# A change to a kernel

A Trainium2 kernel in Tile. Each change is traced through the code before it is run; then its result is given, and at the end why.

## The inputs

From the reference program:

~~~python
D_MODEL = 1024
BATCH = 1
SEQ = 512
DEPTH = 1
HEAD_DIM = 64
A_HEADS = 6
A_BRANCHES = ((128, 1), (512, 4), (2048, 16))
B_HEADS = 4
B_KEY_DIM = 32
B_VAL_DIM = 64
B_GATE_RANK = 16
B_GATE_TAU = 16.0
B_CHUNK = 16
C_HEADS = 6
C_BLOCK = 256
C_TOPK = 3
C_QCHUNK = 16
REL_BUCKETS = 32
REL_MAX_DIST = 2048
D_FF = 4 * D_MODEL
EPS = 1e-6
NEG_INF = -1e30
A_WIDTH = A_HEADS * HEAD_DIM
B_QK = B_HEADS * B_KEY_DIM
B_WIDTH = B_HEADS * B_VAL_DIM
C_WIDTH = C_HEADS * HEAD_DIM
MIX_WIDTH = A_WIDTH + B_WIDTH + C_WIDTH
IN_SIZES = (A_WIDTH, A_WIDTH, A_WIDTH, B_QK, B_QK, B_WIDTH, B_WIDTH, B_GATE_RANK, C_WIDTH, C_WIDTH, C_WIDTH)
IN_WIDTH = sum(IN_SIZES)
kernel_name = "hybrid_dilated_gla_moba_block"
_drawn_inputs = setup_inputs
def setup_inputs(seed: int = 0) -> dict:
    key = jax.random.key(seed)
    ks = jax.random.split(key, 14)
    f32 = jnp.float32
    nrm = lambda k, shape, s: (jax.random.normal(k, shape, f32) * s)
    return {
        "x": nrm(ks[0], (BATCH, SEQ, D_MODEL), 1.0),
        "norm1_w": 1.0 + nrm(ks[1], (DEPTH, D_MODEL), 0.02),
        "w_in": nrm(ks[2], (DEPTH, D_MODEL, IN_WIDTH), D_MODEL ** -0.5),
        "gla_w_a2": nrm(ks[3], (DEPTH, B_GATE_RANK, B_QK), B_GATE_RANK ** -0.5),
        "gla_b_a": nrm(ks[4], (DEPTH, B_QK), 0.1),
        "gla_norm_w": 1.0 + nrm(ks[5], (DEPTH, B_WIDTH), 0.02),
        "w_out": nrm(ks[6], (DEPTH, MIX_WIDTH, D_MODEL), MIX_WIDTH ** -0.5),
        "norm2_w": 1.0 + nrm(ks[7], (DEPTH, D_MODEL), 0.02),
        "w_ff1": nrm(ks[8], (DEPTH, D_MODEL, D_FF), D_MODEL ** -0.5),
        "w_ff2": nrm(ks[9], (DEPTH, D_FF, D_MODEL), D_FF ** -0.5),
        "rel_bias": nrm(ks[10], (REL_BUCKETS, A_HEADS + C_HEADS), 0.2),
        "final_norm_w": 1.0 + nrm(ks[11], (D_MODEL,), 0.02),
    }
def setup_inputs(seed=0):
    import zlib
    import numpy as np
    out = dict(_drawn_inputs(seed))
    spreads = {}
    factors = {'norm1_w': 3.58,
     'gla_b_a': 4.015,
     'gla_norm_w': 8.0,
     'norm2_w': 10.307,
     'final_norm_w': 8.026,
     'rel_bias': 3.944}
    for name, (base, spread) in spreads.items():
        noise = np.random.default_rng([zlib.crc32(name.encode()), seed]).standard_normal(out[name].shape)
        drawn = base * np.exp(spread * noise) if base else spread * noise
        out[name] = __import__('jax').numpy.asarray(drawn.astype(out[name].dtype))
    for name, factor in factors.items():
        out[name] = (out[name] * factor).astype(out[name].dtype)
    return out
~~~

## The kernel

This version passes the check below. Parts that the changes do not touch are left out, as marked.

~~~python
import math
from contextlib import ExitStack
import numpy as np
import concourse.bass as bass
import concourse.tile as tile
from concourse import mybir
from concourse._compat import with_exitstack
F32 = mybir.dt.float32
F32R = mybir.dt.float32r
I32 = mybir.dt.int32
AF = mybir.ActivationFunctionType
OP = mybir.AluOpType
AX = mybir.AxisListType
S = 512
D = 1024
KT = D // 128
NT = S // 128
NB = S // 128
EPS = 1e-6
BIG = 1e30
LEVELS = (64, 32, 16, 8, 4, 2, 1)
KBS = ((2,), (1, 3), (0,))
KO = (0, 1, 2, 5, 3, 4, 6, 7)
TAU = 1.0 / 16.0
LC, LT, LW, LN, WARM = 1.0, 0.5, 1.0, 0.0, 9
BIGS, SLOTS, WPAIRS, SCRATCH = 28, 32, 5, 4096
NC = 5
NH = 4
def part_name(ap):
    name = ap.tensor.name
    return f"{name}:{ap.offset // 512 % 4}" if name[:2] in ("xh", "xl") else name
class Op:
    def __init__(self, eng, method, args, kw):
        self.eng, self.method, self.args, self.kw = eng, method, args, kw
        self.out = args[0]
        self.part = 128 if method == "dma_start" else args[0].shape[0]
        outs = [args[0]]
        inner = [a for a in list(args[1:]) + [v for k, v in kw.items() if k != "accum_out"] if isinstance(a, bass.AP)]
        if kw.get("accum_out") is not None:
            outs.append(kw["accum_out"])
        if method == "tensor_tensor_reduce":
            outs.append(inner.pop())
        self.outs = [part_name(o) for o in outs]
        self.ins = [part_name(a) for a in inner]
        n = 1
        for c in args[0].shape[1:]:
            n *= c
        if eng == "tensor":
            wide, long = inner[-1].dtype == F32, max(n, 250) / 2400
            if method != "matmul":
                self.cost = 0.109
            elif wide and inner[-1].shape[0] == 32:
                self.cost = 0.061
            elif wide:
                self.cost = 0.002 + max(n / 600 / (1 + (args[0].shape[0] == 64)), 0.21)
            else:
                self.cost = 0.0135 + long
        elif eng == "scalar":
            few = sum(a.shape[-1] == 1 and n > 4 for a in inner) + ("accum_out" in kw)
            self.cost = 0.09 + n / 1200 + 0.093 * few
        elif eng == "vector":
            many = method in ("tensor_scalar", "tensor_copy") and all(a.space == bass.MemoryType.SB for a in inner)
            rate = 0.52 if many else 6.25 if method == "reciprocal" else 1.04
            if method == "tensor_reduce":
                n = 512
            rate = 2.1 if method == "tensor_tensor_scan" or method == "copy_predicated" and args[0].shape[-1] < 4 else rate
            self.cost = 0.075 + n * rate / 1000 + 0.06 * sum(a.shape[-1] == 1 and n > 4 for a in inner)
        elif eng == "gpsimd":
            self.cost = 0.15 + n * (0.9 if method == "memset" else 2.1) / 1000
        if method == "dma_start":
            self.cost = 0.06
            self.size = 4 * n * args[0].shape[0]
class Engine:
    def __init__(self, name):
        self.name = name
    def __getattr__(self, method):
        return lambda *args, **kw: Op(self.name, method, args, kw)
class Any:
    def __init__(self, *ops, late=None):
        self.ops = ops
        self.late = late or {}
PE, ACT, DVE, POOL, SP = (Engine(n) for n in ("tensor", "scalar", "vector", "gpsimd", "sync"))
class Plan:
    LAT = 0.12
    def __init__(self, nc, resources):
        self.nc = nc
        self.part = dict(scalar=128, vector=128)
        self.clock = dict(tensor=0.0, scalar=0.0, vector=0.0, gpsimd=0.0, sync=0.0, dge=0.0, dma=0.0)
        self.ready = {}
        self.done = {}
        self.free = {k: [0.0] * n for k, n in resources.items()}
        self.streams = []
        self.now = 0.0
    def spawn(self, gen, prio=0):
        self.streams.append(dict(gen=gen, prio=prio, item=None, at=self.now, sent=None, n=len(self.streams)))
    def fire(self, key, t=None):
        self.done[key] = self.now if t is None else t
    def give(self, res):
        self.free[res].append(self.now)
    def start(self, op, at):
        shift = 0.12 * (op.eng in self.part and min(op.part, self.part[op.eng]) < 128)
        return max([self.clock[op.eng] + shift, at] + [self.ready.get(n, 0.0) for n in op.ins])
    def issue(self, op, at):
# ... lines 104 to 115 left out
    def best(self, st):
        def end(o):
            return self.start(o, st["at"]) + o.cost + st["item"].late.get(o.eng, 0.0)
        return min(st["item"].ops, key=end) if isinstance(st["item"], Any) else st["item"]
    def run(self):
        while self.streams:
            cand, moved = None, False
            for st in list(self.streams):
                while True:
# ... lines 125 to 150 left out
                    first = o[0] if isinstance(o, list) else o
                    t = max(self.start(x, st["at"]) for x in (o if isinstance(o, list) else [o]))
                    if cand is None or (t, st["prio"], st["n"]) < cand[:3]:
                        cand = (t, st["prio"], st["n"], st, o)
                    break
            if cand is None:
# ... lines 157 to 162 left out
            end = 0.0
            for x in o if isinstance(o, list) else [o]:
                end = max(end, self.issue(x, t))
            st["item"], st["sent"] = None, end
@with_exitstack
def hybrid_block_kernel(ctx: ExitStack, tc: tile.TileContext, x0_d, xT_d, x_d, w0_d, wv_d, wqk_d, w1_d, w2_d,
                        ba_d, wa2_d, gw_d, nw2_d, fw_d, rb_d, oh_d, cst_d, lm_d, out_d):
    nc = tc.nc
    consts = ctx.enter_context(tc.tile_pool(name="consts", bufs=1))
    wp = ctx.enter_context(tc.tile_pool(name="wp", bufs=BIGS))
    sp = ctx.enter_context(tc.tile_pool(name="sp", bufs=1))
    dr = ctx.enter_context(tc.tile_pool(name="dr", bufs=1, space=bass.MemoryType.DRAM))
    ps = ctx.enter_context(tc.tile_pool(name="ps", bufs=2, space=bass.MemoryType.PSUM))
    ctx.enter_context(tc.manual_schedule())
    BANKS = dict(mm=2, s=2, pt=2, o=1, g=1)
    plan = Plan(nc, dict(BANKS, raw=3, w=WPAIRS, big=BIGS, raw2=8, part=5, lev=4, cnt=1, few=1))
    spawn, fire, give = plan.spawn, plan.fire, plan.give
    late = dict(copy=LC, tt=LT)
    def slot(name, dt=F32, shape=(128, 512)):
        return sp.tile(list(shape), dt, name=name, tag="slot", bufs=SLOTS)
    def big(name, dt=F32, shape=(128, 1024)):
        return wp.tile(list(shape), dt, name=name, tag="big", bufs=BIGS)
    def quarters(name, dt):
        return sp.tile([128, 4, 512], dt, name=name, tag="four", bufs=4)
    def small(name, shape):
        return sp.tile(list(shape), F32, name=name, tag="small_" + "_".join(map(str, shape)), bufs=16 if shape[1] <= 2 else 3)
    def bank(tag, name):
        return ps.tile([128, 512], F32, name=name, tag=tag, bufs=BANKS[tag])
    def f32(ap):
        return ap.bitcast(F32)
    def copy(out, src):
        return Any(ACT.activation(out, src, AF.Copy), DVE.tensor_copy(out, src), late=dict(vector=late["copy"]))
    def tt(out, a, b, op, dve=None):
        return Any(DVE.tensor_tensor(out, a, b, op=op), POOL.tensor_tensor(out, a, b, op=op),
                   late=dict(vector=late["tt"] if dve is None else dve))
    nw = consts.tile([128, 2, KT], F32)
    cst = consts.tile([128, 1028], F32)
# ... lines 200 to 204 left out
    lmask = consts.tile([128, len(LEVELS), 64], I32)
    rb = consts.tile([128, 128], F32R)
    rbx = consts.tile([128, 12], F32)
    bav = consts.tile([128, 1], F32)
    wa2 = consts.tile([128, 128], F32R)
    wax = consts.tile([128, 128], F32)
    gw = consts.tile([128, 256], F32)
    ones = consts.tile([128, 128], F32R)
    eps = consts.tile([128, 1], F32)
    rstd = consts.tile([128, NT], F32)
    nrstd = consts.tile([128, NT], F32)
    oneh = [slot("oneh", F32R, (128, 320)) for _ in range(2)]
    alT = slot("alT", F32R)
    alr = slot("alr", shape=(128, NT, 3, 32))
    x0n = big("x0n")
    plan.free["big"].pop()
    xT = [None] + [slot("xT") for _ in range(KT - 1)]
    tab = dr.tile([12, 640], F32, name="tab")
    R, Rn8, ssx = slot("R"), slot("Rn8"), slot("ssx")
    xh, xl = ([t[:, k] for t in (quarters(n, F32R), quarters(n, F32R)) for k in range(4)] for n in ("xh", "xl"))
    w0 = []
    pieces = []
    loaded = {}
    raws = {}
    def piece(key, src, n=1024):
        pieces.append((key, src, n))
    def fetch():
        for key, src, n in pieces[1:]:
            if key[0] == "x":
                yield SP.dma_start(xT[key[1]], src)
                fire(("x", key[1]))
                continue
            if key[0] == "x3":
                yield ("wait", "values" if key[2] else ("v", 1, 0))
                x3[key[1:]] = slot("x3")
                yield SP.dma_start(x3[key[1:]], src)
                continue
            yield ("take", "raw")
            yield ("take", "big")
            raw = raws[key] = big("wraw")
            yield SP.dma_start(raw[:, :n], src)
            fire(("raw", key))
    def parts(key, src, n=1024):
# ... lines 248 to 253 left out
        if key == ("0", 0):
            yield ("wait", "nw")
        yield (DVE.tensor_copy(hi[:, :n], src[:, :n]) if key == ("0", 0) else ACT.activation(hi[:, :n], src[:, :n], AF.Copy))
        fire(("wh", key))
        if key == ("0", 0):
            yield ("wait", ("xl", 0))
        yield DVE.tensor_tensor(lo[:, :n], src[:, :n], f32(hi[:, :n]), op=OP.subtract)
        fire(("w", key))
    def give_w():
        give("w")
        give("big")
        give("big")
    def cut():
        for key, src, n in pieces:
            if key[0] in ("x", "x3"):
                continue
            yield ("wait", ("raw", key))
            yield from parts(key, raws.pop(key), n)
            give("raw")
            give("big")
            if key[0] == "1" and (key[1] % 8 == 0 and key[1] or key[1] == 31):
                yield from cut2((key[1] + 7) // 8)
            if key == ("v", 1, 3):
                yield from cut2(0)
    quads = {}
    def fetch2():
        yield ("wait", ("raw", ("1", 5)))
        for c in range(1, NC):
            for q in ((0, 0), (1, 0), (1, 1), (0, 1)):
                for ip in range(2):
                    yield ("take", "raw2")
                    yield ("take", "big")
                    t = quads[c, q, ip] = big("w2raw")
                    yield SP.dma_start(t, w2_d[c, q[0], q[1], ip])
                fire(("quad", c, q))
            spawn(sums2(c), 4)
    def fetch0():
        yield ("wait", ("qk", 5))
        spawn(sums0(), 3)
        for q in ((0, 0), (1, 1), (0, 1), (1, 0)):
            quads[q] = []
            for ip in range(2):
                yield ("take", "big")
                quads[q].append(big("woraw"))
                yield SP.dma_start(quads[q][ip], w2_d[0, q[0], q[1], ip])
            fire(("quad", 0, q))
# ... lines 300 to 360 left out
    B = {}
    def products(c):
        if not c:
            return ((0, "X", True, ((0, 0),)), (4, "W", True, ((1, 1),)), (6, "W", False, ((1, 0),)), (2, "X", False, ((1, 0),)),
                    (3, "X", False, ((1, 1),)), (1, "Y", True, ((0, 0),)), (5, "X", False, ((0, 1),)))
        if c < NC - 1:
            return ((0, "X", True, ((0, 0),)), (1, "Y", True, ((0, 0),)), (2, "X", False, ((0, 1),)), (3, "Z", True, ((1, 1),)),
                    (4, "X", False, ((1, 1),)), (5, "Z", False, ((0, 1),)), (6, "X", False, ((1, 0),)))
        return ((0, "X", True, ((0, 0),)), (4, "W", True, ((1, 1),)), (1, "Y", True, ((0, 0),)), (6, "W", False, ((1, 0),)),
                (2, "X", False, ((1, 0),)), (3, "X", False, ((1, 1),)), (5, "X", False, ((0, 1),)))
# ... lines 371 to 406 left out
        yield ACT.activation(xh[k], xT[k], AF.Copy, scale=nw[:, 0, k:k + 1])
# ... lines 408 to 415 left out
        yield DVE.tensor_tensor(ssx, ssx, sq, op=OP.add)
        fire(("ssx", k))
    def newton(y, m, t):
        yield DVE.tensor_tensor(t, y, y, op=OP.mult)
        yield DVE.scalar_tensor_tensor(t, t, -0.5, m, op0=OP.mult, op1=OP.mult)
        yield DVE.scalar_tensor_tensor(y, t, 1.5, y, op0=OP.add, op1=OP.mult)
    def rsqrt(y, m, t):
        yield ACT.activation(y, m, AF.Ln)
        yield ACT.activation(y, y, AF.Exp, scale=-0.5)
        yield from newton(y, m, t)
    def load_small():
        yield ("wait", "zeros")
        for t, d in ((cst, cst_d), (rbx[:32], rb_d[:32]), (rb[64:67, :12], rb_d[32:]), (bav, ba_d), (wax[:16], wa2_d)):
            yield POOL.dma_start(t, d)
        for i in range(2):
            yield POOL.dma_start(oneh[i][:67], oh_d[:, i * 320:(i + 1) * 320])
        fire("consts")
        spawn(bias_table(oneh), 1)
        spawn(stacked(), 1)
        yield POOL.dma_start(lmask, lm_d)
        yield POOL.dma_start(gw, bass.AP(tensor=gw_d.tensor, offset=gw_d.offset, ap=[[0, 128], [1, 256]]))
# ... lines 437 to 458 left out
        yield DVE.tensor_tensor(dl, diag, f32(dh), op=OP.subtract)
# ... lines 460 to 463 left out
        yield [PE.matmul(rps, ones, d, start=(d is dh), stop=(d is dl)) for d in (dh, dl)]
# ... lines 465 to 471 left out
    def stacked():
        yield ACT.activation(rb[:32, :12], rbx[:32], AF.Copy)
        yield DVE.tensor_tensor(rb[32:64, :12], rbx[:32], f32(rb[:32, :12]), op=OP.subtract)
        yield ACT.activation(wa2[:16], wax[:16], AF.Copy)
        yield ACT.activation(wa2[32:48], wax[:16], AF.Copy)
        yield DVE.tensor_tensor(wa2[64:80], wax[:16], f32(wa2[:16]), op=OP.subtract)
        fire("stacked")
    def bias_table(oneh):
        yield ("wait", "b")
        for i in range(2):
            yield ("take", "go"[i])
            vt = bank("go"[i], "vt")
            yield PE.matmul(vt[:, :320], rb, oneh[i], start=True, stop=True)
            vals = slot("vals", shape=(12, 320))
            yield DVE.tensor_copy(vals, vt[:12, :320])
            give("go"[i])
            yield POOL.dma_start(tab[:, i * 320:(i + 1) * 320], vals)
        fire("tab")
    vB = [slot(f"vB{i}", shape=(128, 2, 256)) for i in range(2)]
    vS = {}
    st = {}
    G = []
    hs = [{} for _ in range(NC)]
    def halves(c, f):
        j, ip, i = f // 4, f // 2 % 2, f % 2
        if (j, ip) not in hs[c]:
            yield ("take", "big")
            hs[c][j, ip] = big("h", F32, (128, 2, 2, 256))
        return hs[c][j, ip][:, :, i]
    def split2(ap):
        return ap.rearrange("p (a b) -> p a b", a=2)
    def mix_out(k, src, res):
        f = KO.index(k)
        h = yield from halves(0, f)
        yield ACT.activation(h, split2(src), AF.Copy)
        give(res)
        fire(("h", 0, f))
# ... lines 509 to 513 left out
    def first():
        for k in range(KT):
            yield ("wait", ("xh", k) if k else "xh00")
            yield ("wait", ("wh", ("0", k)))
            wh, wl = loaded.pop(("0", k))
            for i, (xx, ww) in enumerate(((xh[k], wh), (xl[k], wh), (xh[k], wl))):
                if i:
                    yield ("wait", (("xl", k), ("w", ("0", k)))[i - 1])
                kw = dict(start=(k == 0 and i == 0), stop=(k == KT - 1 and i == 2))
                ops = ([PE.matmul(acc_v[t][:, :272], xx[:, t * 128:(t + 1) * 128], ww[:, :272], **kw) for t in range(NT)]
                       + [PE.matmul(acc_q, ww[:, 272:400], xx, **kw), PE.matmul(acc_k, ww[:, 400:528], xx, **kw)])
                if k + i == 0:
                    yield ops[:2]
                    yield ("wait", ("xh", 0))
                    ops = ops[2:]
                yield ops
# ... lines 530 to 533 left out
    def gla():
# ... lines 535 to 552 left out
        yield PE.matmul(zps, wa2, alT, start=True, stop=True)
        ab = slot("ab")
        la = slot("la")
        yield ACT.activation(ab, zps, AF.Abs, bias=bav)
        yield DVE.tensor_scalar(la, zps, bav, 0.0, op0=OP.add, op1=OP.min)
# ... lines 558 to 560 left out
        yield DVE.tensor_tensor(kB, acc_k, R, op=OP.mult)
# ... lines 562 to 565 left out
        yield ACT.activation(ab, ab, AF.Exp, scale=-1.0)
        yield ACT.activation(ab, ab, AF.Ln, bias=1.0)
        yield DVE.tensor_tensor(la, la, ab, op=OP.subtract)
        b = slot("b")
        yield DVE.tensor_tensor_scan(b, smask, la, 0.0, op0=OP.mult, op1=OP.add)
# ... lines 571 to 618 left out
        for n in range(NB - 1):
            sn = slot("sn", shape=(128, 256))
            if n == 0:
                yield DVE.tensor_copy(sn, ups[n])
            else:
                yield DVE.scalar_tensor_tensor(sn, sprev, dec[:, n:n + 1], ups[n], op0=OP.mult, op1=OP.add)
            if n:
                give("go"[n - 1])
# ... lines 627 to 645 left out
        for i, r in enumerate("go"):
            yield DVE.tensor_tensor(oB[i].rearrange("p t c -> p (t c)"), outs[i], dv[i].rearrange("p h v -> p (h v)"), op=OP.add)
            give(r)
        for i in range(2):
            ov = oB[i].rearrange("p t (h v) -> p (t h) v", h=4)
            of = oB[i].rearrange("p t c -> p (t c)")
            sq = slot("sq")
            yield ACT.activation(sq, of, AF.Square)
            m8, y8, t8 = (small(x, (128, 8)) for x in ("m8", "y8", "t8"))
            yield DVE.tensor_reduce(m8, sq.rearrange("p (g v) -> p g v", v=64), axis=AX.X, op=OP.add)
            yield DVE.tensor_scalar(m8, m8, 1.0 / 64.0, EPS, op0=OP.mult, op1=OP.add)
            yield from rsqrt(y8, m8, t8)
            yield DVE.tensor_tensor(ov, ov, y8[:, :, None].to_broadcast([128, 8, 64]), op=OP.mult)
        yield ("wait", "G")
        for i in range(2):
            yield DVE.tensor_tensor(oB[i].rearrange("p t c -> p (t c)"), oB[i].rearrange("p t c -> p (t c)"), G[i], op=OP.mult)
        for f in range(2):
            r = "go"[f]
            yield ("take", r)
            yp = bank(r, "yp")
            yield [PE.transpose(yp[:, t * 128:(t + 1) * 128], oB[t // 2][:, t % 2, f * 128:(f + 1) * 128], ident)
                   for t in range(NT)]
            spawn(mix_out(3 + f, yp, r), 1)
    def levels(b, kB, qB, lev):
        for li, L in enumerate(LEVELS):
            yield ("take", "lev")
            m = S // (2 * L)
            e = slot("e")
            kq = slot("kq")
            bv, ev, kv, qv, kqv = (x.rearrange("p (m l) -> p m l", l=2 * L) for x in (b, e, kB, qB, kq))
            ref = bv[:, :, L - 1:L].to_broadcast([128, m, L])
            yield DVE.tensor_tensor(ev[:, :, :L], ref, bv[:, :, :L], op=OP.subtract)
            yield DVE.tensor_tensor(ev[:, :, L:], bv[:, :, L:], ref, op=OP.subtract)
            yield ACT.activation(e, e, AF.Exp, scale=TAU)
            yield DVE.tensor_tensor(kqv[:, :, :L], kv[:, :, :L], ev[:, :, :L], op=OP.mult)
            yield DVE.tensor_tensor(kqv[:, :, L:], qv[:, :, L:], ev[:, :, L:], op=OP.mult)
            lev[li] = kq
            fire(("lev", li))
# ... lines 684 to 688 left out
        yield ACT.activation(ek, ek, AF.Exp, scale=TAU)
        yield DVE.tensor_tensor(ek, kB, ek, op=OP.mult)
# ... lines 691 to 693 left out
        yield ACT.activation(eq, b, AF.Exp, scale=TAU)
        yield DVE.tensor_tensor(eq, qB, eq, op=OP.mult)
        qk = slot("qk")
        yield DVE.tensor_tensor(qk, qB, kB, op=OP.mult)
# ... lines 698 to 712 left out
    def attention(e):
        yield ("wait", "tab")
        yield ("wait", "attn")
        for p in range(6):
            nb = slot("nb")
            yield SP.dma_start(nb, bass.AP(tensor=tab.tensor, offset=tab.offset + (2 * p + e) * 640, ap=[[1, 128], [1, 512]]))
            yield ("wait", ("qk", p))
            q2, k2, kl = st[p]
            A0, A1, A2 = slot("P0"), slot("P1"), slot("P2", shape=(128, 256))
            P = [A1[:, 384:512], A2[:, 0:256], A1[:, 0:384], A0[:, 0:512]]
# ... lines 723 to 741 left out
            for kbs in KBS:
                for qb in range(min(kbs), NB):
                    yield ("wait", (p, e, qb))
                yield ("take", "pt")
# ... lines 746 to 748 left out
                ops = []
                for kb in kbs:
                    off[kb] = n
                    for qb in range(kb, NB):
                        ops.append(PE.transpose(pt[:, n:n + 128], P[qb][:, kb * 128:(kb + 1) * 128], flip))
                        n += 128
                yield ops
                spawn(turned(pt, n, off, kbs, (p, e)), 1)
    def values():
        for ps_ in ((0, 1), (2, 3), (4, 5)):
            for p in ps_:
                yield ("wait", ("v", p // 4, NT - 1))
                for kbs in KBS:
                    for e in range(2):
                        yield ("wait", ("th", p, e, kbs))
            pos = []
            for r in "og"[:len(ps_)]:
                yield ("take", r)
                pos.append(bank(r, "po"))
            ops = []
            for p, po in zip(ps_, pos):
                for kbs in KBS:
                    th = [st.pop(("th", p, e, kbs))[0] for e in range(2)]
                    n = 0
                    for kb in kbs:
                        w_ = slice(n, n + 512 - 128 * kb)
                        n = w_.stop
                        for e in range(2):
                            rows = slice(64 * e, 64 * e + 64)
                            o = p % 4 * 128 + 64 * e
                            v = vS[p // 4, kb][:, o:o + 64]
                            ops.append(PE.matmul(po[rows, 128 * kb:], v, th[e][:, w_], start=(kb == 2), stop=(kb == 0),
                                                 skip_group_check=True))
            yield ops
            for p, po, r in zip(ps_, pos, "og"):
                spawn(mix_out(p if p < 3 else p + 2, po, r), 1)
        fire("values")
    def softmax(P, s, nb, key):
        mn, z, rz = (small(x, (128, 1)) for x in ("mn", "z", "rz"))
        yield DVE.tensor_tensor_reduce(P, s, nb, 1.0, 3e38, OP.add, OP.min, mn)
        give("s")
        yield ACT.activation(P, P, AF.Exp, bias=mn, scale=-1.0, accum_out=z)
        yield DVE.reciprocal(rz, z)
        yield Any(DVE.tensor_scalar(P, P, rz, None, op0=OP.mult), ACT.activation(P, P, AF.Copy, scale=rz),
                  late=dict(vector=LN))
        fire(key)
    def turned(pt, n, off, kbs, key):
        th = slot("th")
        yield Any(ACT.activation(th[:, :n], pt[:, :n], AF.Copy), DVE.tensor_copy(th[:, :n], pt[:, :n]),
                  late=dict(vector=late["copy"]))
        give("pt")
        st["th", *key, kbs] = (th, off)
        fire(("th", *key, kbs))
    def dense(acc, w, ah, al, first, last, ks=range(8), cols=slice(0, 512), k0=0):
        wh, wl = w
        ks = list(ks)
        for i, k in enumerate(ks):
            w_ = slice((k0 + i) * 128, (k0 + i + 1) * 128)
            yield [PE.matmul(acc, ww[:, w_], xx[:, cols], start=(first and i + j == 0),
                             stop=(last and i == len(ks) - 1 and j == 2))
                   for j, (ww, xx) in enumerate(((wh, ah[k]), (wh, al[k]), (wl, ah[k])))]
    def v_out(g, t, acc):
        n = 256 if g else 512
        v = vS[g, t] = slot("v", shape=(128, n))
        yield ACT.activation(v, acc[:, :n], AF.Copy, scale=rstd[:, t:t + 1])
        fire(("v", g, t))
        if g:
            sg, rg = (x[:, t % 2] for x in gates[t // 2])
            yield ACT.activation(rg, acc[:, n:], AF.Copy, scale=nrstd[:, t:t + 1])
        give("mm")
        if not g:
            return
        yield ("prio", 2)
        yield DVE.tensor_scalar(sg, rg, 80.0, None, op0=OP.min)
        yield DVE.tensor_tensor(rg, rg, gw, op=OP.mult)
        if t % 2:
            spawn(gate(t // 2), 2)
    def v_proj(g):
        if not gates:
            gates.extend(tuple(slot(x, shape=(128, 2, 256)) for x in ("sg", "rg")) for _ in range(2))
        hl = []
        for c in range(4):
            yield ("wait", ("w", ("v", g, c)))
            hl.append(loaded.pop(("v", g, c)))
        for t in range(NT):
            yield ("take", "mm")
            acc = bank("mm", "vps")
            ts = slice(t * 128, (t + 1) * 128)
            for k in range(KT):
                wh, wl = hl[k // 2]
                w_ = slice((k % 2) * 512, (k % 2) * 512 + 512)
                yield [PE.matmul(acc, xx[:, ts], ww[:, w_], start=(k + j == 0), stop=(k == 7 and j == 2))
                       for j, (xx, ww) in enumerate(((xh[k], wh), (xl[k], wh), (xh[k], wl)))]
                if t == NT - 1 and k % 2:
                    give_w()
            if t == 0:
                yield ("wait", "rstd")
                yield ("wait", "consts")
            spawn(v_out(g, t, acc), 0.5)
    def q_out(p, acc):
        yield ("wait", "R")
        tq = slot("tq")
        rv = bass.AP(tensor=acc.tensor, offset=acc.offset + 127, ap=[acc.ap[0], [128, NB], [-1, 128]])
        yield DVE.tensor_tensor(tq.rearrange("p (n l) -> p n l", l=128), rv,
                                Rn8.rearrange("p (n l) -> p n l", l=128), op=OP.mult)
# ... lines 854 to 865 left out
        yield DVE.tensor_tensor(tk, acc, R, op=OP.mult)
# ... lines 867 to 886 left out
    def qk_proj(p):
        for i, out in enumerate((q_out, k_out)):
            yield ("wait", ("w", ("qk", p, i)))
            yield ("take", "mm")
            acc = bank("mm", "qkps")
            yield from dense(acc, loaded.pop(("qk", p, i)), xh, xl, True, True)
            give_w()
            spawn(out(p, acc), 0.5)
    gates = []
    def gate(i):
        sg, rg = gates[i]
        y, d = (slot(x, shape=(128, 2, 256)) for x in ("y", "d"))
        yield ACT.activation(sg, sg, AF.Exp)
        yield ACT.activation(y, sg, AF.Ln, bias=1.0)
        yield ACT.activation(y, y, AF.Exp, scale=-1.0)
        yield DVE.scalar_tensor_tensor(d, sg, 1.0, y, op0=OP.add, op1=OP.mult)
        yield DVE.scalar_tensor_tensor(d, d, -2.0, y, op0=OP.add, op1=OP.mult)
        yield DVE.tensor_tensor(rg, d, rg, op=OP.mult)
        G.append(rg.rearrange("p t c -> p (t c)"))
        if i:
            fire("G")
    x3 = {}
    yH, yL = ([quarters(n, F32R) for _ in range(2)] for n in ("yh", "yl"))
    yh, yl = ([t[:, k] for t in y for k in range(4)] for y in (yH, yL))
    ssq = {}
    def square_sum(t, half):
        q = small("ssq", (128, 1))
        yield ACT.activation(slot("junk"), x3[t, half], AF.Square, accum_out=q)
        if t in ssq:
            yield DVE.scalar_tensor_tensor(ssq[t], q, 1.0 / D, ssq[t], op0=OP.mult, op1=OP.add)
            fire(("ssq", t))
        else:
            ssq[t] = small("m", (128, 1))
            yield DVE.tensor_scalar(ssq[t], q, 1.0 / D, EPS, op0=OP.mult, op1=OP.add)
    def inv_rms(t):
        yield ("wait", ("ssq", t))
        plan.done.pop(("ssq", t))
        m = ssq.pop(t)
        y, tmp = (small(x, (128, 1)) for x in ("y", "tmp"))
        yield ACT.activation(y, m, AF.Ln)
        yield ACT.activation(y, y, AF.Exp, scale=-0.5)
        yield DVE.scalar_tensor_tensor(tmp, y, m, y, op0=OP.mult, op1=OP.mult)
        yield DVE.scalar_tensor_tensor(y, tmp, -3.0, y, op0=OP.add, op1=OP.mult)
        st["inv", t] = y
    def x2_out(t, half):
        both = t in ssq
        yield from square_sum(t, half)
        if both:
            yield from inv_rms(t)
            y = st.pop(("inv", t))
            for hf in range(2):
                spawn(y_out(t, hf, y), 1)
    def load_nw():
        yield ("wait", ("v", 1, 0))
        yield ("take", "big")
        st["nw2"] = t = big("nw2")
        yield SP.dma_start(t, bass.AP(tensor=nw2_d.tensor, offset=nw2_d.offset, ap=[[0, 128], [1, 1024]]))
        yield ACT.activation(t, t, AF.Copy, scale=-0.5)
        fire("nw2")
    scaled = []
    def y_out(t, half, y):
        y0 = slot("y0")
        yield ("wait", "nw2")
        yield DVE.scalar_tensor_tensor(y0, x3[t, half], y, st["nw2"][:, half * 512:half * 512 + 512], op0=OP.mult, op1=OP.mult)
        scaled.append(t)
        if len(scaled) == 2 * NT:
            give("big")
        r = (("pt", "pt"), ("o", "g"))[t % 2][half]
        yield ("take", r)
        pt = bank(r, "yps")
        yield [PE.transpose(pt[:, i * 128:(i + 1) * 128], y0[:, i * 128:(i + 1) * 128], ident) for i in range(4)]
        src = pt.rearrange("p (k c) -> p k c", k=4)
        hi, lo = (x[half][:, :, t * 128:(t + 1) * 128] for x in (yH, yL))
        yield ACT.activation(hi, src, AF.Copy)
        yield DVE.tensor_tensor(lo, src, f32(hi), op=OP.subtract)
        give(r)
        for k in range(half * 4, half * 4 + 4):
            fire(("y", t, k))
    def h_out(c, f, acc, r="mm"):
        h = yield from halves(c, f)
        yield ACT.activation(h, split2(acc), AF.Relu)
        give(r)
        yield Any(ACT.activation(h, h, AF.Square), DVE.tensor_tensor(h, h, h, op=OP.mult), late=dict(vector=1.0))
        fire(("h", c, f))
    def a_parts(c):
        ends = c in (0, NC - 1)
        def new(name, dt=F32):
            return slot(name, dt, (128, 2, 256))
        def split(n, src):
            for ip in range(2):
                yield ("take", "part")
                hi, lo = new("Ah", F32R), new("Al", F32R)
                yield ACT.activation(hi, src[ip], AF.Copy)
                yield DVE.tensor_tensor(lo, src[ip], f32(hi), op=OP.subtract)
                A[c, n, ip] = (hi, lo)
                fire(("A", c, n, ip))
        def quad(j, half):
            return [hs[c][j, ip][:, half] for ip in range(2)]
        def made(name, a, b, op):
            d = []
            for ip in range(2):
                d.append(new(name))
                yield DVE.tensor_tensor(d[ip], a[ip], b[ip], op=op)
            return d
        def urgent(o):
            if c == NC - 1:
                yield ("prio", 1.4 + o)
        def give_h():
            give("big")
            give("big")
        if not c:
            yield ("wait", ("v", 1, 1))
            yield ("prio", 1)
        for f in range(4):
            yield ("wait", ("h", c, f))
        q00, q01 = quad(0, 0), quad(0, 1)
        yield from split(0, q00)
        if not c:
            yield ("wait", "values")
        s3 = yield from made("s3", q00, q01, OP.subtract)
        yield from urgent(1)
        if ends:
            yield from split(4, s3)
        yield from urgent(2)
        for f in range(4, 8):
            yield ("wait", ("h", c, f))
        q10, q11 = quad(1, 0), quad(1, 1)
        if c:
# ... lines 1015 to 1018 left out
        yield from urgent(4)
        s1 = yield from made("s1", q01, q11, OP.add)
        s2 = yield from made("s2", s1, q00, OP.subtract)
        give_h()
# ... lines 1023 to 1025 left out
        yield from urgent(6)
        if not c:
            yield from split(1, q10)
        s4 = yield from made("s4", q10, s2, OP.subtract)
        if not ends:
            yield from split(4, s3)
        yield from split(5, s4)
        if not ends:
            yield from split(6, q11)
        give_h()
    A = {}
    def tag(c, b):
        return dict(X="mm", Y="s", W="s")[b] if not c else dict(X="s", Y="pt", Z="pt", W="mm")[b]
    def add(c, i, q, accs, cols=(slice(0, 512),)):
        n, b_, _, targets = products(c)[i]
        for blk, half in targets:
            t = 2 * blk + q
            if c == NC - 1 and n != 5:
                yield ("prio", 1.3 + i + 2 * (n == 4))
            for acc, cs in zip(accs, cols):
                yield DVE.tensor_tensor(x3[t, half][:, cs], acc[:, :cs.stop - cs.start], x3[t, half][:, cs], op=OP.add)
            if c in (0, NC - 1) and not any((blk, half) in p[3] for p in products(c)[i + 1:]):
                if not c:
                    spawn(x2_out(t, half), 0)
                else:
                    spawn(square_sum(t, half), 0)
                    spawn(weighted(t, half), 9)
        if not any(p[1] == b_ and not p[2] for p in products(c)[i + 1:]):
            give(tag(c, b_))
        fire(("add", c, b_, q))
    def tail(bk):
        ys = {}
        def total(t, acc, cs=slice(0, 512)):
            yield DVE.tensor_tensor(x3[t, 1][:, cs], acc, x3[t, 1][:, cs], op=OP.add)
        def squares(t, cs=slice(0, 512)):
            q = st["q", t] = small("ssq", (128, 1))
            yield ACT.activation(slot("junk")[:, cs], x3[t, 1][:, cs], AF.Square, accum_out=q)
        def mean(t):
            yield DVE.scalar_tensor_tensor(ssq[t], st.pop(("q", t)), 1.0 / D, ssq[t], op0=OP.mult, op1=OP.add)
        def estimate(t):
            ys[t] = y = small("y", (128, 1))
            yield ACT.activation(y, ssq[t], AF.Ln)
            yield ACT.activation(y, y, AF.Exp, scale=-0.5)
        def root(t):
            y, tmp = ys[t], small("tmp", (128, 1))
            yield DVE.scalar_tensor_tensor(tmp, y, ssq[t], y, op0=OP.mult, op1=OP.mult)
            yield DVE.scalar_tensor_tensor(y, tmp, -3.0, y, op0=OP.add, op1=OP.mult)
        def rows(t):
            return slice(t * 128, (t + 1) * 128)
        def second(t, cs=slice(0, 512)):
            n, fs = cs.stop - cs.start, slice(512 + cs.start, 512 + cs.stop)
            of = slot("of")[:, :n]
            yield DVE.scalar_tensor_tensor(of, x3[t, 1][:, cs], ys[t], fw[:, fs], op0=OP.mult, op1=OP.mult)
            yield SP.dma_start(out_d[rows(t), fs], of)
        def first_half(t, eng, dma=SP):
            xw = st.pop(("xw", t))
            yield (ACT.activation(xw, xw, AF.Copy, scale=ys[t]) if eng is ACT else
                   DVE.tensor_scalar(xw, xw, ys[t], None, op0=OP.mult))
            yield dma.dma_start(out_d[rows(t), :512], xw)
        c, one, two = NC - 1, slice(0, 256), slice(256, 512)
        yield ("wait", ("sum", c, 3, 0, 0))
        X = [bk["X", q][0] for q in range(2)]
        yield from total(2, X[0])
        fire(("add", c, "X", 0))
        yield from squares(2)
        yield from mean(2)
# ... lines 1092 to 1131 left out
    def weighted(t, half):
        yield ("wait", "fw")
        yield ("wait", ("w", ("2", NC - 1, 5, 1)))
        if "last w" not in st:
            st["last w"] = small("lw", (128, 1))
            yield POOL.tensor_copy(st["last w"], f32(loaded["2", NC - 1, 5, 1][1][:, :1]))
        st["xw", t] = xw = slot("xw")
        yield POOL.tensor_tensor(xw, x3[t, half], fw[:, half * 512:half * 512 + 512], op=OP.mult)
        fire(("xw", t))
    fw = None
    def load_fw():
        nonlocal fw
        yield ("wait", ("cut2", NC - 1, 1))
        yield ("take", "big")
        fw = big("fw")
        yield SP.dma_start(fw, bass.AP(tensor=fw_d.tensor, offset=fw_d.offset, ap=[[0, 128], [1, 1024]]))
        yield ACT.activation(fw, fw, AF.Copy, scale=-0.5)
        fire("fw")
    def ffn():
        accs = {}
        def half_dense(f, cols, ts):
            for k in range(KT):
                for t in ts:
                    yield ("wait", ("y", t, k))
                yield from dense(accs[f][:, cols], loaded["1", f], yh, yl, k == 0, k == 7, ks=(k,), cols=cols, k0=k)
        def ff1(f):
            yield ("wait", ("w", ("1", f)))
            yield ("take", "mm")
            accs[f] = bank("mm", "f1")
            yield from half_dense(f, slice(0, 512), range(4))
            give_w()
            spawn(h_out(f // 8 + 1, f % 8, accs[f]), 1)
        def ff1_first():
            rs = ("s", "s", "mm", "mm")
            for f in range(NH):
                yield ("wait", ("w", ("1", f)))
                yield ("take", rs[f])
                accs[f] = bank(rs[f], "f1")
                yield from half_dense(f, slice(256, 512), range(2, 4))
            for f in range(NH):
                yield from half_dense(f, slice(0, 256), range(2))
                give_w()
                spawn(h_out(1, f, accs[f], rs[f]), 1)
# ... lines 1175 to 1186 left out
    def ff2(c):
# ... lines 1188 to 1190 left out
            for o, (n, b_, new, _) in enumerate(products(c)):
# ... lines 1192 to 1205 left out
                for ip, i, q, js in steps:
# ... lines 1207 to 1212 left out
                    if not new and m + js[0] == 0:
                        yield ("wait", ("add", c, b_, q))
                        plan.done.pop(("add", c, b_, q))
                    for h_ in js:
# ... lines 1217 to 1232 left out
    def main():
        yield from first()
        yield from v_proj(0)
        for p in range(6):
            yield from qk_proj(p)
        yield from v_proj(1)
        yield from ff2(0)
        yield from ffn()
# ... lines 1241 to 1258 left out
    def first_x():
        for i, cs in enumerate((slice(0, 272), slice(272, 528))):
            yield SP.dma_start(x0n[:, cs], x0_d[:, cs])
            fire(("x", 0, i))
    def norm_weights():
        yield ("wait", ("x", 0, 0))
        yield DVE.tensor_copy(nw.rearrange("p a b -> p (a b)"), x0n[:, 256:272])
        fire("nw")
    def zeros():
        for z in (f32(rb), f32(wa2), f32(oneh[0]), f32(oneh[1]), alr, f32(alT)):
            yield POOL.memset(z, 0.0)
        for i in range(3):
            for e in range(2):
                yield POOL.memset(f32(klz[i][e][64 - 64 * e:128 - 64 * e]), 0.0)
        fire("zeros")
    def start():
        key, src, n = pieces[0]
# ... lines 1276 to 1307 left out
    spawn(attention(1), 0)
    spawn(values(), 0)
    plan.run()
def _bucket(n):
    n = np.maximum(n, 0)
    logv = np.log(np.maximum(n, 1).astype(np.float32) / 16).astype(np.float32) / np.float32(math.log(2048 / 16))
    large = np.minimum(16 + (logv * np.float32(16)).astype(np.int32), 31)
    return np.where(n < 16, n, large)
# ... lines 1316 to 1341 left out
def kernel(x, norm1_w, w_in, gla_w_a2, gla_b_a, gla_norm_w, w_out, norm2_w, w_ff1, w_ff2, rel_bias, final_norm_w):
# ... lines 1343 to 1346 left out
    x, norm1_w, w_in, gla_w_a2, gla_b_a, gla_norm_w, w_out, norm2_w, w_ff1, w_ff2, rel_bias, final_norm_w = a
    oh, ind, cst, lm = _constants()
    wi = w_in[0]
    aq, ak, av, bq, bk, bv, br, ba, cq, ck, cv = np.split(
        wi, [384, 768, 1152, 1280, 1408, 1664, 1920, 1936, 2320, 2704], axis=1)
    def kt(w):
        return w.reshape(w.shape[0] // 128, 128, w.shape[1])
    w0 = kt(np.concatenate([bv, ba, bq, bk], axis=1))
    wv = np.stack([kt(np.concatenate(v, axis=1)).reshape(4, 2, 128, 512).transpose(0, 2, 1, 3).reshape(4, 128, 1024)
                   for v in ((av, cv[:, :128]), (cv[:, 128:], br))])
    def cols(w):
        m = w.shape[1] // 128
        return w.reshape(-1, 128, m, 128).transpose(2, 1, 0, 3)
    q_ = np.concatenate([cols(aq), cols(cq)])
    k_ = np.concatenate([cols(ak), cols(ck)])
    wqk = np.stack([q_, k_], axis=1).reshape(12, 128, 1024)
    wo = w_out[0].reshape(8, 128, 1024)[list(KO)].reshape(1024, 1024)
    w1 = cols(w_ff1[0]).reshape(32, 128, 1024)
    w2 = np.concatenate([wo, w_ff2[0]]).reshape(NC, 2, 2, 2, 128, 2, 512).transpose(0, 1, 5, 2, 4, 3, 6).reshape(NC, 2, 2, 2, 128, 1024)
    nw = np.stack([n.reshape(8, 128).T for n in (norm1_w, norm2_w)], axis=1)
    xT = x[0].T.reshape(8, 128, 512)
    ins = dict(x0=np.concatenate([xT[0, :, :256], nw.reshape(128, 16), xT[0, :, 256:]], axis=1), xT=xT[1:], x=x[0], w0=w0, wv=wv, wqk=wqk, w1=w1, w2=w2,
               ba=gla_b_a.reshape(128, 1), wa2=gla_w_a2[0], gw=gla_norm_w.reshape(1, 256), nw2=norm2_w.reshape(1, 1024), fw=final_norm_w.reshape(1, 1024),
               rb=np.concatenate([rel_bias, ind]), oh=oh, cst=cst, lm=lm)
    nc = _bacc.Bacc("TRN2", target_bir_lowering=False, num_devices=1, dynamic_dma_scratch_size=SCRATCH)
    arrays, args = {}, []
    for name, arr in ins.items():
        arr = np.ascontiguousarray(arr)
        arrays[f"in_{name}"] = arr
        args.append(nc.dram_tensor(f"in_{name}", arr.shape, mybir.dt.from_np(arr.dtype), kind="ExternalInput").ap())
    args.append(nc.dram_tensor("out_0", (512, 1024), F32, kind="ExternalOutput").ap())
# ... lines 1378 to 1382 left out
~~~

## The check

Each version is built for the chip and then run in the instruction-level simulator with its race detector on. The run must end, and the outputs must be finite and agree with the reference within bounds. A version can fail by a data race, a semaphore race, a deadlock, NaN or inf, wrong values, a read of memory that it has not written, or a refusal by the build. The simulator fills memory that was never written with NaN and refuses most reads of bytes that still belong to an earlier tile. Tile gives a tile its slot at its first write; tiles of one tag take their slots in the order in which the code first writes them, while other ready work may be reordered; a deadlock over slots is found when the kernel is built.

## Change 1, to the kernel above

~~~diff
--- before.py
+++ after.py
@@ -20,15 +20,19 @@
 BIG = 1e30
 LEVELS = (64, 32, 16, 8, 4, 2, 1)
 KBS = ((2,), (1, 3), (0,))
-KO = (0, 1, 2, 5, 3, 4, 6, 7)
+KO = (0, 1, 3, 4, 2, 5, 6, 7)
 TAU = 1.0 / 16.0
 LC, LT, LW, LN, WARM = 1.0, 0.5, 1.0, 0.0, 9
-BIGS, SLOTS, WPAIRS, SCRATCH = 28, 32, 5, 4096
+BIGS, SLOTS, WPAIRS, SCRATCH = 27, 34, 5, 4096
 NC = 5
 NH = 4
 def part_name(ap):
     name = ap.tensor.name
-    return f"{name}:{ap.offset // 512 % 4}" if name[:2] in ("xh", "xl") else name
+    if name[:2] in ("xh", "xl"):
+        return f"{name}:{ap.offset // 512 % 4}"
+    if name[:2] in ("yh", "yl"):
+        return f"{name}:{ap.offset // 256 % 2}"
+    return name
 class Op:
     def __init__(self, eng, method, args, kw):
         self.eng, self.method, self.args, self.kw = eng, method, args, kw
@@ -235,7 +239,7 @@
                 fire(("x", key[1]))
                 continue
             if key[0] == "x3":
-                yield ("wait", "values" if key[2] else ("v", 1, 0))
+                yield ("wait", ("values", 4 if key[2] else 2))
                 x3[key[1:]] = slot("x3")
                 yield SP.dma_start(x3[key[1:]], src)
                 continue
@@ -657,6 +661,7 @@
             yield from rsqrt(y8, m8, t8)
             yield DVE.tensor_tensor(ov, ov, y8[:, :, None].to_broadcast([128, 8, 64]), op=OP.mult)
         yield ("wait", "G")
+        yield ("prio", -1)
         for i in range(2):
             yield DVE.tensor_tensor(oB[i].rearrange("p t c -> p (t c)"), oB[i].rearrange("p t c -> p (t c)"), G[i], op=OP.mult)
         for f in range(2):
@@ -665,7 +670,7 @@
             yp = bank(r, "yp")
             yield [PE.transpose(yp[:, t * 128:(t + 1) * 128], oB[t // 2][:, t % 2, f * 128:(f + 1) * 128], ident)
                    for t in range(NT)]
-            spawn(mix_out(3 + f, yp, r), 1)
+            spawn(mix_out(3 + f, yp, r), -1)
     def levels(b, kB, qB, lev):
         for li, L in enumerate(LEVELS):
             yield ("take", "lev")
@@ -757,7 +762,7 @@
     def values():
         for ps_ in ((0, 1), (2, 3), (4, 5)):
             for p in ps_:
-                yield ("wait", ("v", p // 4, NT - 1))
+                yield ("wait", ("v", int(p > 1), NT - 1))
                 for kbs in KBS:
                     for e in range(2):
                         yield ("wait", ("th", p, e, kbs))
@@ -775,14 +780,14 @@
                         n = w_.stop
                         for e in range(2):
                             rows = slice(64 * e, 64 * e + 64)
-                            o = p % 4 * 128 + 64 * e
-                            v = vS[p // 4, kb][:, o:o + 64]
+                            o = (p - 2 if p > 1 else p) * 128 + 64 * e
+                            v = vS[int(p > 1), kb][:, o:o + 64]
                             ops.append(PE.matmul(po[rows, 128 * kb:], v, th[e][:, w_], start=(kb == 2), stop=(kb == 0),
                                                  skip_group_check=True))
             yield ops
             for p, po, r in zip(ps_, pos, "og"):
-                spawn(mix_out(p if p < 3 else p + 2, po, r), 1)
-        fire("values")
+                spawn(mix_out(p if p < 3 else p + 2, po, r), 0)
+            fire(("values", ps_[0]))
     def softmax(P, s, nb, key):
         mn, z, rz = (small(x, (128, 1)) for x in ("mn", "z", "rz"))
         yield DVE.tensor_tensor_reduce(P, s, nb, 1.0, 3e38, OP.add, OP.min, mn)
@@ -808,19 +813,18 @@
                              stop=(last and i == len(ks) - 1 and j == 2))
                    for j, (ww, xx) in enumerate(((wh, ah[k]), (wh, al[k]), (wl, ah[k])))]
     def v_out(g, t, acc):
-        n = 256 if g else 512
+        n = 512 if g else 256
         v = vS[g, t] = slot("v", shape=(128, n))
         yield ACT.activation(v, acc[:, :n], AF.Copy, scale=rstd[:, t:t + 1])
         fire(("v", g, t))
-        if g:
+        if not g:
             sg, rg = (x[:, t % 2] for x in gates[t // 2])
             yield ACT.activation(rg, acc[:, n:], AF.Copy, scale=nrstd[:, t:t + 1])
         give("mm")
-        if not g:
+        if g:
             return
         yield ("prio", 2)
-        yield DVE.tensor_scalar(sg, rg, 80.0, None, op0=OP.min)
-        yield DVE.tensor_tensor(rg, rg, gw, op=OP.mult)
+        yield [DVE.tensor_scalar(sg, rg, 80.0, None, op0=OP.min), DVE.tensor_tensor(rg, rg, gw, op=OP.mult)]
         if t % 2:
             spawn(gate(t // 2), 2)
     def v_proj(g):
@@ -899,9 +903,9 @@
         yield ACT.activation(sg, sg, AF.Exp)
         yield ACT.activation(y, sg, AF.Ln, bias=1.0)
         yield ACT.activation(y, y, AF.Exp, scale=-1.0)
-        yield DVE.scalar_tensor_tensor(d, sg, 1.0, y, op0=OP.add, op1=OP.mult)
-        yield DVE.scalar_tensor_tensor(d, d, -2.0, y, op0=OP.add, op1=OP.mult)
-        yield DVE.tensor_tensor(rg, d, rg, op=OP.mult)
+        yield [DVE.scalar_tensor_tensor(d, sg, 1.0, y, op0=OP.add, op1=OP.mult),
+               DVE.scalar_tensor_tensor(d, d, -2.0, y, op0=OP.add, op1=OP.mult),
+               DVE.tensor_tensor(rg, d, rg, op=OP.mult)]
         G.append(rg.rearrange("p t c -> p (t c)"))
         if i:
             fire("G")
@@ -937,7 +941,7 @@
             for hf in range(2):
                 spawn(y_out(t, hf, y), 1)
     def load_nw():
-        yield ("wait", ("v", 1, 0))
+        yield ("wait", ("values", 4))
         yield ("take", "big")
         st["nw2"] = t = big("nw2")
         yield SP.dma_start(t, bass.AP(tensor=nw2_d.tensor, offset=nw2_d.offset, ap=[[0, 128], [1, 1024]]))
@@ -995,14 +999,15 @@
             give("big")
             give("big")
         if not c:
-            yield ("wait", ("v", 1, 1))
+            yield ("wait", ("v", 1, 0))
             yield ("prio", 1)
         for f in range(4):
             yield ("wait", ("h", c, f))
         q00, q01 = quad(0, 0), quad(0, 1)
         yield from split(0, q00)
         if not c:
-            yield ("wait", "values")
+            yield ("wait", ("values", 2))
+            yield ("prio", 0.5)
         s3 = yield from made("s3", q00, q01, OP.subtract)
         yield from urgent(1)
         if ends:
@@ -1353,7 +1358,7 @@
         return w.reshape(w.shape[0] // 128, 128, w.shape[1])
     w0 = kt(np.concatenate([bv, ba, bq, bk], axis=1))
     wv = np.stack([kt(np.concatenate(v, axis=1)).reshape(4, 2, 128, 512).transpose(0, 2, 1, 3).reshape(4, 128, 1024)
-                   for v in ((av, cv[:, :128]), (cv[:, 128:], br))])
+                   for v in ((av[:, :256], br), (av[:, 256:], cv))])
     def cols(w):
         m = w.shape[1] // 128
         return w.reshape(-1, 128, m, 128).transpose(2, 1, 0, 3)
~~~

### Trace

1. Hunks in order.
- `KO` becomes (0,1,3,4,2,5,6,7). It is used by `mix_out` and by the host `wo`. `BIGS` goes 28→27 and `SLOTS` 32→34.
- `part_name` gets sub-names for yh/yl, which feed only the `Plan` cost model.
- `fetch`: the x3 loads wait on ("values",2) or ("values",4).
- `gla`: prio -1, and `mix_out` at -1.
- `values`: new group index `int(p > 1)`, new offset `o`, `mix_out` at prio 0, and a fire per pair with keys 0, 2, 4.
- `v_out`: widths swap, the gate part moves to g=0, and two DVE ops become one list.
- `gate`: three DVE ops become one list.
- `load_nw` waits on ("values",4).
- `a_parts`: new waits ("v",1,0) and ("values",2), prio 0.5.
- Host `wv`: groups (av[:, :256], br) and (av[:, 256:], cv).

2. Space. A big slot is 4096 B per partition and a "slot" slot is 2048 B. Before: 28·4096 + 32·2048 = 114688 + 65536 = 180224. After: 27·4096 + 34·2048 = 110592 + 69632 = 180224. The total is unchanged, so no new refusal for space.

3. Value layout. Group 0 is 256 + 256 = 512 columns and group 1 is 128 + 384 = 512, so the reshape holds.
- p=0,1: group 0, o = 0/64 and 128/192, ending at 256 = n. These are av heads 0–3.
- p=2: group 1, o = 0/64, which is av[:, 256:384].
- p=3,4,5: o = 128, 256, 384 (+64), which is cv 0..384, ending at 512 = n.
- `q_` stacks three aq tiles and then three cq tiles, so the pairs match.
- `acc[:, n:]` for g=0 is br, 256 wide, matching `rg`.

4. `KO`. `mix_out` computes `f = KO.index(k)` and the host takes `w_out...[list(KO)]`. Position f therefore holds feature block KO[f] on both sides.
- f 0..3 are k = 0,1,3,4: pairs 0, 1 and the two GLA blocks.
- f 4..7 are k = 2,5,6,7: pairs 2, 3, 4, 5.
- `a_parts` waits on ("h",0,0..3) and then ("h",0,4..7), so the mapping stays consistent.

5. Do the moved gate reads have writers?
- `gates` is filled by `if not gates:` in `v_proj(0)`. `gates = []` exists by then, because the generators run inside `plan.run()`.
- `rg` is written by the ACT copy, `sg` by the `min`, and `nrstd` is covered by ("wait","rstd").
- The remaining new read is `DVE.tensor_tensor(rg, rg, gw, op=OP.mult)`.

6. Who writes `gw` before that read? `load_small` does `fire("consts")`, then `POOL.dma_start(lmask, lm_d)`, and only then `POOL.dma_start(gw, ...)`. So "consts" fires before `gw` is issued. `v_proj` waits on its weight pieces, "rstd" and "consts", so no wait there names `gw`. Before the change the read came in `v_proj(1)`, after all six `qk_proj`. Now it comes after the first tile of `v_proj(0)`.
- The plan's `ready.get(n, 0.0)` gives 0 for an unwritten name, so it would not hold the read back. Trace order follows simulated time.
- After the fire, the two POOL DMAs cost 0.06 each and wait on no key.
- The read needs `first()` (8·3·6 = 144 matmuls at about 0.12–0.23, roughly 23 units), plus 24 more matmuls (about 5.4), plus two ACT copies.
- `zeros` is 6 memsets of at most 0.15 + 512·0.9/1000 = 0.61 each and 6 more on `klz`, so about 7 units or less. The seven DMAs follow.
- `gw` is therefore traced near time 8, far before about 30. The competing POOL work, the `tab` DMAs, waits on "b".
- Once the write is traced first, Tile orders the read behind it. The gap is closed by the margin in time.

7. Order of `G`. `gate(0)` is spawned at t=1 and `gate(1)` at t=3, about 11 units of matmul later. `G.append` follows each gate's last yield, and `fire("G")` comes only when i=1. Could `gate(1)` overtake `gate(0)`?
- Both run the same chain at prio 2.
- If both are starved on ACT or DVE until the same start time, the tie `(t, prio, n)` goes to the older stream, `gate(0)`.
- `gate(0)` cannot fall behind at any stage, so G[0] belongs to tiles 0–1.
- Could `gate(0)` read the t=0 half before it is written? `v_out(0,0)` is older at equal prio and ready earlier, and its list issues both ops together, so it precedes `v_out(0,1)`.

8. Batched lists. The start is taken as the max over the members, and each is issued in list order.
- The `min` reads `rg` before the multiply overwrites it.
- `d` is written, rewritten and then read.
- The instruction order on DVE is the same as before, and Tile supplies the semaphores.

9. New wait keys.
- ("values",0/2/4) fire once per pair. The printed waiters use only 2 and 4.
- The plain key "values" no longer fires. All printed waiters (`fetch`, `a_parts`) are changed. `ff2`, `start`, `sums0` and `carry` are left out.
- Does `fetch` blocking on ("values",2) starve something that `values` needs? Pair (2,3) needs ("v",1,3), and therefore the group 1 weights. Previously half 1 of x3 waited on "values", which already needed ("v",1,3), and half 0 waited on ("v",1,0), which needs all four ("v",1,c) pieces. So the v pieces precede any x3 piece.
- `values` also needs qk 0–5, which `main` runs before `v_proj(1)`. The piece order is in left-out lines. No printed cycle appears.

10. Banks o and g.
- `values` takes both only after all its waits.
- `gla` takes one for `yp` after "G", and `mix_out` gives it back after ("take","big") in `halves`.
- "G" now fires early, so the GLA blocks take big (0,1) early, and pair (0,1) takes (0,0).
- These two h tiles live through the qk phase, while the resource count drops to 27.
- If big runs dry, `give_w` in `qk_proj` still returns two per projection, independent of o and g. The wait clears without a cycle.
- In `halves`, two streams could race on (1,0): k=2 and k=5 are spawned together. One may yield ("take","big") while the other also finds the key missing.
- If `run` advances a stream through a free take at once, the first creates the tile before the second checks. A double creation needs big to be empty at that instant. `run` is partly left out, so this is possible but not shown.

11. Who guards x3 readers and "slot" pressure? `add` reads `x3[t, half]` with no wait of its own.
- Product 0 targets (0,0). Its operand `split(0, q00)` is gated only by ("v",1,0) and h 0..3, which can precede ("values",2).
- The matmuls of `ff2(0)` start only after `v_proj(1)` in `main`. ("values",2) needs ("v",1,3), one ACT copy later, plus free banks and about 16 matmuls.
- A product with hi/lo terms takes several units, so `fetch` most likely creates x3 first. The waits inside `ff2` are left out.
- For half 1, ("values",4) equals the old "values" moment.
- The four gate slots now live from `v_proj(0)` onward. Group 0 values stay four slots, x3 and nw2 load later, and two slots are added. The peak cannot be formed from the printed lines.

12. Weighing. Indices, shapes and space agree, and no fault is certain. The open risks all end at the build: a slot deadlock from the long-lived gate tiles against 34 slots, big starvation at 27, and an x3 lookup before creation. The riskiest new access is the early `gw` read. It is closed by `POOL.dma_start(gw, ...)` following `fire("consts")` with no key wait, long before `first()` ends. The forecast is a pass.

Verdict before the run: it passes the check (chance of passing: 66 in 100).

### Result

The version read memory that it had not written, or went out of bounds.

~~~text
RuntimeError: Attempt to read data for sbuf tensor sg_453 (id: 99) accessed memory that's potentially conflicting with
  - kq_590 (line 186, id: 122)
~~~

## Trying a fix

The message says a read of `sg_453` touches bytes still owned by `kq_590`; line 186, the `slot` helper, is given for `kq_590`. A half of `sg` is thus read unwritten. `gate(i)` runs `Exp` over both halves, but is spawned by the odd tile's `v_out` alone. Step 7 trusts ties to age, yet `spawn` sets `n=len(self.streams)`, which shrinks as streams end, so a younger stream can hold the smaller `n`. Moving the gate part to `v_proj(0)` sets it beside GLA work on DVE; there the odd tile likely overtook the even one. A repair must make `gate` wait for the even tile's writes; a key does so whatever the priorities. `G.append` relies on the same order, so `G` is keyed by `i`. `halves` is rechecked after its take, for two streams sharing one tile.

~~~diff
--- before.py
+++ after.py
@@ -495,5 +495,5 @@
     vS = {}
     st = {}
-    G = []
+    G = {}
     hs = [{} for _ in range(NC)]
     def halves(c, f):
@@ -501,5 +501,8 @@
         if (j, ip) not in hs[c]:
             yield ("take", "big")
-            hs[c][j, ip] = big("h", F32, (128, 2, 2, 256))
+            if (j, ip) in hs[c]:
+                give("big")
+            else:
+                hs[c][j, ip] = big("h", F32, (128, 2, 2, 256))
         return hs[c][j, ip][:, :, i]
     def split2(ap):
@@ -826,4 +829,5 @@
         yield ("prio", 2)
         yield [DVE.tensor_scalar(sg, rg, 80.0, None, op0=OP.min), DVE.tensor_tensor(rg, rg, gw, op=OP.mult)]
+        fire(("sg", t))
         if t % 2:
             spawn(gate(t // 2), 2)
@@ -899,4 +903,5 @@
     gates = []
     def gate(i):
+        yield ("wait", ("sg", 2 * i))
         sg, rg = gates[i]
         y, d = (slot(x, shape=(128, 2, 256)) for x in ("y", "d"))
@@ -907,6 +912,6 @@
                DVE.scalar_tensor_tensor(d, d, -2.0, y, op0=OP.add, op1=OP.mult),
                DVE.tensor_tensor(rg, d, rg, op=OP.mult)]
-        G.append(rg.rearrange("p t c -> p (t c)"))
-        if i:
+        G[i] = rg.rearrange("p t c -> p (t c)")
+        if len(G) == 2:
             fire("G")
     x3 = {}
~~~

Each gate now starts only after both halves of its `sg` and `rg` are traced, and `G` no longer depends on which gate ends first. The even `v_out` needs nothing from `gate`, so the wait adds no cycle. Tile sizes and counts stay the same. What remains is slot pressure at 34 slots and 27 big tiles, and the lookup of `x3`. These rest on left-out lines, so a pass is likely but not sure. Chance of passing: 69 in 100.

The patched version passed the check.

The pass confirms that the missing order before `gate` was the fault. The patch cures it: the wait holds back only a read that came too early, and nothing of the change is given up. The `G` and `halves` hunks were tested by no run alone; the version was not run on a chip. `square_sum` shows a like gap: it sets `ssq[t]` before the yield that writes it, and the second stream tests only `if t in ssq`.

## Why change 1 failed

The rule: in a kernel whose planner fixes the trace order, a reader of a tile that several streams fill must be ordered after each of their writes to the part it reads, and the planner's times and priorities do not promise that order. Before the change `v_out` spawned `gate` the same way from `v_proj(1)`; only plan timing, about 5.4 units of matmul per tile, kept the order. By the code, a chip would compute `y` and `d` from wrong bytes, so the gate would be wrong (not run).

The trace in hindsight. Step 7 asked the right question and closed it wrongly: "`v_out(0,0)` is older at equal prio and ready earlier ... so it precedes `v_out(0,1)`." Age does not break the tie, as the first try recounts. Nor is the even list surely ready earlier: `start` takes the DVE clock, and `part_name` gives both halves of `rg` one name, so a delayed even list likely loses its lead.

No `fire` or wait joined the even write to `gate`, and that was visible. The same step's claims that the tie goes to "the older stream, `gate(0)`" and that `gate(0)` "cannot fall behind at any stage" are unsupported for the same reason.

Step 5 named the `min` as the writer of `sg` without asking whether both halves are written before the read. Step 8's "The instruction order on DVE is the same as before" holds only within one list, not between streams. Step 12 ranked `gw` as the riskiest read and omitted `sg`, and its "The open risks all end at the build" did not hold: the simulator refused a read after the build.

The patched version leaves the `gw` read and the risks of step 11 as they were, and it passed. It also guards the `G` order and the double creation of step 10, which no run showed to fail. The counts in steps 2, 3 and 6 hold.

To carry over. When a change moves or batches work in a kernel whose own planner fixes the trace order, check that a stream reading a tile filled in parts by several streams is ordered after each write to the parts it reads, by a key, by being spawned after that write, or by another wait that implies it. Read how the tie-break value is computed before taking spawn order for issue order.
